# A change to a kernel

A Trainium2 kernel in raw Bass. Each change is traced through the code before it is run; then its result is given, and at the end why.

## The inputs

From the reference program:

~~~python
D_MODEL = 1024
BATCH = 1
SEQ = 512
DEPTH = 2
HEAD_DIM = 64
NSA_HEADS = 8
NSA_KV_HEADS = 2
NSA_GROUP = NSA_HEADS // NSA_KV_HEADS
SB_HEADS = 8
CMP_BLOCK = 32
CMP_STRIDE = 16
SLC_BLOCK = 64
SLC_TOPK = 16
WINDOW = 512
WIN_QBLOCK = 128
SLC_QCHUNK = 64
SB_QBLOCK = 128
D_FF = 2816
CONV_WIDTH = 3
ROPE_THETA = 10000.0
RMS_EPS = 1e-6
NEG_INF = -1e30
FORCE_BONUS = 1e4
NSA_WIDTH = NSA_HEADS * HEAD_DIM
KV_WIDTH = NSA_KV_HEADS * HEAD_DIM
SB_WIDTH = SB_HEADS * HEAD_DIM
IN_SPLITS = (NSA_WIDTH, 6 * KV_WIDTH, 3 * NSA_HEADS, 3 * SB_WIDTH, 2 * D_MODEL)
IN_WIDTH = sum(IN_SPLITS)
DEPTH_2 = 1
NA_HEADS = 8
NA_WIDTH = NA_HEADS * HEAD_DIM
NA_ROWS = 8
NA_COLS = 16
GRID_W = 64
DIL_PAIRS = ((128, 1), (512, 4), (2048, 16))
NB_GROUPS = len(DIL_PAIRS)
NB_HEADS_PER_GROUP = 4
NB_HEADS = NB_GROUPS * NB_HEADS_PER_GROUP
NB_WIDTH = NB_HEADS * HEAD_DIM
ALIBI_MAX_EXP = 8.0
LOCAL_QBLOCK = 64
N_IN = 3 * NA_WIDTH + 3 * NB_WIDTH + 2 * D_MODEL
NORM_EPS = 1e-6
def setup_inputs(seed=0):
    out = dict(first_inputs(seed))
    for name, value in second_inputs(seed + 1).items():
        if name != "x":
            out[name + "_2"] = value
    return out
def setup_inputs(seed=0):
    import zlib
    import numpy as np
    out = dict(_drawn_inputs(seed))
    spreads = {}
    factors = {'ck_pe': 28.492,
     'ck_b1': 48.519,
     'cv_pe': 4.859,
     'cv_b1': 7.888,
     'conv_b': 4.051,
     'g_post_ffn': 3.237,
     'ffn1_pre_g_2': 3.345,
     'ffn1_post_g_2': 4.931,
     'na_rpb_2': 2.773,
     'mix_post_g_2': 2.782,
     'ffn2_pre_g_2': 3.945,
     'ffn2_post_g_2': 5.8}
    for name, (base, spread) in spreads.items():
        noise = np.random.default_rng([zlib.crc32(name.encode()), seed]).standard_normal(out[name].shape)
        drawn = base * np.exp(spread * noise) if base else spread * noise
        out[name] = jnp.asarray(drawn.astype(out[name].dtype))
    for name, factor in factors.items():
        out[name] = (out[name] * factor).astype(out[name].dtype)
    return out
~~~

## The kernel

This version passes the check below. Parts that the changes do not touch are left out, as marked.

~~~python
import concourse.bass as bass
from concourse import mybir
from contextlib import ExitStack
import numpy as np
P = 128
T = 512
D = 1024
KT = D // P
TT = T // P
HD = 64
FF = 2816
FT = FF // P
FH = FT // 2
DEPTH = 2
# ... lines 15 to 19 left out
QSCALE = HD ** -0.5
NBH = 12
SLOPES = [float(np.exp2(np.float32(-8.0 * (h + 1.0) / NBH))) for h in range(NBH)]
UL = 70
VL = UL // 2
UNITS = DEPTH * UL + 111
TAB_DMAS = 64
def _columns(parts):
    cols, at = {}, 0
# ... lines 29 to 32 left out
CONST_COLS, CONST_N = _columns((("ident", P), ("negtri", P), ("causal", P), ("strictneg", P), ("strict01", P),
                                ("cmpadd", TT * NCMP), ("cmpmul", TT * NCMP), ("invfreq", 1), ("sinsign", 1)))
CONST2_COLS, CONST2_N = _columns((("dist0", 3 * P), ("dist1", P), ("dist2", P), ("namask", 3 * 32), ("sel", 2 * P)))
ORDER = (1, 4, 4)
BAND = 48
TOEP = 16 * BAND
WIN = 2 * P
NA_KIND, NA_COL, NA_V = (0, 1, 1, 2), (0, 8, 24, 32), ((0, 1), (4, 5), (5, 6), (2, 3))
V_COL = (0, 16, 32, 48, 8, 24, 40)
BAND_KEY, BAND_V = (0, 64, 192, 256), ((0, 1), (4, 5), (5, 6), (2, 3))
# ... lines 43 to 52 left out
        to, (at, n) = (c, CONST_COLS[name]) if name in CONST_COLS else (c2, CONST2_COLS[name])
# ... lines 54 to 78 left out
    sel = np.zeros((4, 2, P), np.float32)
# ... lines 80 to 83 left out
def build(nc, A, consts, consts2, toep, out):
# ... lines 85 to 89 left out
    with ctx:
        def sem(name):
            return ctx.enter_context(nc.semaphore(name))
        def keep(name, shape, dt=f32):
            return ctx.enter_context(nc.sbuf_tensor(name, shape, dt))
# ... lines 95 to 112 left out
        def C(name):
            at, n = CONST_COLS[name]
            return cst[:, at:at + n]
        ident = C("ident")
        class Region:
            def __enter__(self):
                self.stack = ExitStack()
                self.stack.__enter__()
                return self
            def get(self, name, shape, dt=f32):
                return self.stack.enter_context(nc.sbuf_tensor(name, shape, dt))
            def __exit__(self, *a):
                self.stack.__exit__(*a)
# ... lines 126 to 182 left out
                    gb = n.get("gb", [P, T])
        with Region() as r:
            with Region() as q:
                a2hi = q.get("a2hi", [P, FT, T], f32r)
# ... lines 187 to 223 stand in the diff
                    ga2 = n.get("ga2", [P, T])
                    gb2 = n.get("gb2", [P, T])
        with Region() as r:
            ostage = r.get("ostage", [P, TT, D])
        def C2(name):
            at, n = CONST2_COLS[name]
            return cst2[:, at:at + n]
        pair = [ctx.enter_context(nc.psum_tensor(f"pair{i}", [P, 2, 512], f32)) for i in range(4)]
        bank = [pair[i // 2][:, i % 2, :] for i in range(8)]
# ... lines 233 to 240 left out
        dve_read = sem("dve_read")
# ... lines 242 to 255 left out
        S = type("Named", (), SEMS)
# ... lines 257 to 259 left out
        NK, NA_ = len(NSA), len(NSA_SCORES)
        SBN = 4 * TT
        def sb_step(n):
            j = TT - 1 - n % TT
# ... lines 264 to 269 stand in the diff
        block = ctx.enter_context(nc.Block())
        w_in, w_in2 = A["w_in"], A["w_in_2"]
        @block.sync
        def _(sp):
            def unit(v, s, parts):
                sp.wait_ge(lo_ready, 2 * v + s + 1)
                for dst, src in parts:
                    sp.dma_start(dst, src).then_inc(w_loaded[s], 16)
            def wide(W, c0, s):
                src = W.rearrange("(k p) c -> p k c", p=P)[:, :, bass.ds(c0, 256)]
                dst = raw[:, s, :].rearrange("p (k c) -> p k c", k=8)
                return [(dst[:, 0:4], src[:, 0:4]), (dst[:, 4:8], src[:, 4:8])]
# ... lines 282 to 303 left out
            with sp.Fori(0, DEPTH) as l:
                v0 = l * VL
                W = w_in[l]
# ... lines 307 to 336 left out
            def na_tables(r):
                for h in range(8):
                    src = bass.AP(tensor=toep.tensor, offset=(15 * h + 7 - r) * TOEP, ap=[[BAND, 16], [TOEP, 8], [1, BAND]])
                    sp.dma_start(tab[16 * r:16 * r + 16, h], src).then_inc(S.tab_in, 16)
            def ffn(v, pre):
                with sp.Fori(0, FH) as i:
                    for s in range(2):
                        unit(v + i, s, twin(A[pre + "_w_gate_2"][0], (2 * i + s) * P, A[pre + "_w_up_2"][0], (2 * i + s) * P, s))
                with sp.Fori(0, KT) as m:
                    for s in range(2):
                        unit(v + FH + m, s, half_rows(A[pre + "_w_down_2"][0], m, s, s))
# ... lines 348 to 364 stand in the diff
            unit(v2 + 34, 1, wide(A["w_out_2"][0], 0, 1))
            unit(v2 + 35, 0, wide(A["w_out_2"][0], 256, 0))
            unit(v2 + 35, 1, wide(A["w_out_2"][0], 512, 1))
            unit(v2 + 36, 0, wide(A["w_out_2"][0], 768, 0))
# ... lines 369 to 390 left out
        def _(act):
            def upper(v, s, first=False):
                act.wait_ge(w_loaded[s], 32 * (v + 1))
                if not first:
                    act.wait_ge(tile_done, 4 * v + 2 * s - 2)
                act.activation(whi[:, s, :], raw[:, s, :], ACT.Copy).then_inc(hi_ready, 1)
            def tile(v, s, mt):
                act.wait_ge(tile_done, 4 * v + 2 * s + mt + 1)
# ... lines 399 to 480 left out
            with act.Fori(0, DEPTH) as l:
# ... lines 482 to 542 left out
                def nsa_exp(a):
# ... lines 544 to 548 left out
                    for hf in range(2):
                        o = act.activation(nP[:, a % 3, hf, 0:w], pair[a % 2][:, hf, 0:w], ACT.Exp,
                                           bias=nstat[:, 0, 2 * a + hf:2 * a + hf + 1], accum_out=nstat[:, 1, 2 * a + hf:2 * a + hf + 1])
# ... lines 552 to 601 left out
                with act.Fori(0, FH) as i:
                    for s in range(2):
                        v = v0 + 16 + i
                        f = 2 * i + s
                        for mt, dst in ((0, tg), (1, tu)):
# ... lines 607 to 610 left out
                            at = 176 * l + f + FT * mt
                            act.activation(dst[:, 0], bank[2 * s + mt][:, :], ACT.Identity,
                                           bias=convc[:, bass.ds(at + 132, 1)], scale=convc[:, bass.ds(at + 88, 1)]).then_inc(S.aff_done, 1)
# ... lines 614 to 624 left out
            def ffn2(u0, n, m, f0):
                if n > 4 * DEPTH:
                    pre_norm(n, m)
                with act.Fori(0, FH) as i:
                    for q in range(2):
# ... lines 630 to 633 left out
                        act.activation(tg[:, 0], bank[2 * s][:, :], ACT.Silu).then_inc(S.gelu_done, 1)
                        upper(v + 1, s)
                        act.wait_ge(S.act_mul, f + 1)
                        act.activation(a2hi[:, bass.ds(2 * i + q, 1)].rearrange("p o t -> p (o t)"), tu[:, 1], ACT.Copy).then_inc(S.act_hi_done, 1)
# ... lines 638 to 686 stand in the diff
                                   bank[2 * s][:, :].rearrange("p (l r) -> p r l", r=dil), ACT.Copy,
                                   scale=QSCALE if c == 0 else 1.0).then_inc(S.bqk_act, 1)
                else:
                    to = bv0[:, 0:2] if g == 0 else bv[:, g - 1, 0:2]
                    act.activation(to, bank[2 * s][:, :].rearrange("p (i c) -> p i c", i=2), ACT.Copy).then_inc(S.bqk_act, 1)
                upper(v + 1, s)
                if u == 0:
                    for h in range(4):
                        act.activation(dtab0[:, h], C2("dist0"), ACT.Copy, scale=-SLOPES[h])
                if u == 1:
                    for h in range(8):
                        o = act.activation(dtab[:, h], C2(f"dist{1 + h // 4}"), ACT.Copy, scale=-SLOPES[4 + h])
                    o.then_inc(S.dtab_set, 1)
                if u == 4:
                    act.wait_ge(S.bqk_dve, 3)
                    act.activation(bv0[0:HD, 4:7], bv0[HD:P, 0:3], ACT.Copy).then_inc(S.bqk_act, 1)
            def dil_exp(a):
                g, t, i, tiles = DIL[a]
                n = WIN // len(tiles) if g else WIN
                act.wait_ge(S.dil_biased, a + 1)
# ... lines 707 to 717 left out
            def back_in_order(u):
                dil = ORDER[u // 2]
                act.wait_ge(S.dil_pv, DIL_END[u])
                act.activation(ob[:, u].rearrange("p (l r) -> p r l", r=dil),
                               bank[6 + u % 2][:, :].rearrange("p (r l) -> p r l", r=dil), ACT.Copy).then_inc(S.ob_copied, 1)
# ... lines 723 to 726 left out
                dil_copy(a)
                if a - 1 in DIL_END:
                    back_in_order(DIL_END.index(a - 1))
# ... lines 730 to 746 stand in the diff
            ffn2(73, 12, 6, DEPTH * FT + FT)
            last = KT // 2 - 1
            with act.Fori(0, last) as i:
# ... lines 750 to 771 left out
        def _(dve):
            def tile(v, s, mt):
                dve.drain()
                dve.wait_ge(tile_done, 4 * v + 2 * s + mt + 1)
# ... lines 776 to 880 left out
            with dve.Fori(0, DEPTH) as l:
# ... lines 882 to 1019 left out
                with dve.Fori(0, FH) as i:
                    for s in range(2):
                        v = v0 + 16 + i
                        f = 2 * i + s
                        for mt, dst in ((0, tg), (1, tu)):
                            tile(v, s, mt)
                            at = 176 * l + f + FT * mt
# ... lines 1027 to 1044 left out
            def ffn2(u0, n, m, f0):
                if n > 4 * DEPTH:
                    pre_norm(n, m)
                with dve.Fori(0, FH) as i:
                    for q in range(2):
# ... lines 1050 to 1053 left out
                        dve.tensor_tensor(tu[:, 1], bank[2 * s + 1][:, :], tg[:, 0], ALU.mult).then_inc(S.act_mul, 1)
                        dve.drain().then_inc(dve_read, 1)
                        dve.wait_ge(S.act_hi_done, f + 1)
                        dve.tensor_tensor(a2lo[:, bass.ds(2 * i + q, 1)].rearrange("p o t -> p (o t)"), tu[:, 1],
                                          a2hi[:, bass.ds(2 * i + q, 1)].rearrange("p o t -> p (o t)").bitcast(f32), ALU.subtract).then_inc(S.act_ready, 1)
                dve.memset(acc[:, :], 0.0)
            ffn2(0, 8, 4, DEPTH * FT)
# ... lines 1061 to 1119 stand in the diff
                                      bank[2 * s + 1][:, :].rearrange("p (l r) -> p r l", r=dil),
                                      QSCALE if c == 0 else 1.0, None, ALU.mult).then_inc(S.bqk_dve, 1)
                else:
                    to = bv0[:, 2:4] if g == 0 else bv[:, g - 1, 2:4]
                    dve.tensor_copy(to, bank[2 * s + 1][:, :].rearrange("p (i c) -> p i c", i=2)).then_inc(S.bqk_dve, 1)
                dve.drain().then_inc(dve_read, 1)
                if u == 4:
                    dve.wait_ge(S.bqk_act, 3)
                    dve.tensor_copy(bv0[HD:P, 4:7], bv0[0:HD, 1:4]).then_inc(S.bqk_dve, 1)
            dve.wait_ge(S.dtab_set, 1)
            def dil_bias(a):
                g, t, i, tiles = DIL[a]
# ... lines 1132 to 1135 left out
                for hf in range(2):
                    for m, i in enumerate(tiles):
                        h = 2 * t + hf
                        col = 16 * g + 4 * h + i
                        at = BAND_KEY[i] - P * i + P
# ... lines 1141 to 1144 left out
            def dil_scale(a):
                g, t, i, tiles = DIL[a]
# ... lines 1147 to 1150 left out
                by = dil_cols(2, g, t, tiles).rearrange("p h (i o) -> p h i o", o=1).broadcast_to([P, 2, len(tiles), WIN // len(tiles)])
                dve.tensor_tensor(pr, pr, by, ALU.mult).then_inc(S.dil_scaled, 1)
            dil_bias(0)
            dil_bias(1)
            for a in range(ND):
                dil_scale(a)
                if a + 2 < ND:
# ... lines 1158 to 1187 stand in the diff
            out_proj(v2 + 34, 1, 11)
            post_norm(11, 1.0)
            ffn2(73, 12, 6, DEPTH * FT + FT)
            down(v2 + 47, 1, 13)
# ... lines 1192 to 1196 left out
        def _(pe):
# ... lines 1198 to 1225 left out
            H = (hh, hl)
            def two_tiles(v, s, inp=H, ready=None):
                ks = [(k, k) for k in range(KT)]
                dense(v, s, inp, KT, 256, [(2 * s, ks, 0), (2 * s + 1, ks, P)], ready)
# ... lines 1230 to 1236 left out
            def tokens_major(v, s, n, c0, outs, order=None):
                for i in range(TT):
                    b, at = outs(i)
# ... lines 1240 to 1244 left out
            def v_tiles(v, s, order=None):
                opened(v, s)
                for i, o in tokens_major(v, s, 256, 0, lambda i: (2 * s + i // 2, (i % 2) * 256), order):
                    if i % 2 == 1:
                        o.then_inc(tile_done, 1)
# ... lines 1250 to 1256 left out
            def h_tiles(m):
                return lambda k: pe.wait_ge(S.h_ready, KT * m + k + 1)
# ... lines 1259 to 1272 left out
            def add_zeros(b, start):
                return pe.matmul(bank[b][:, :].rearrange("p (a c) -> p a c", a=TT), zeros_bf[:, :],
                                 ident_bf[:, :].rearrange("p (o c) -> p o c", o=1).broadcast_to([P, TT, P]), start=start, stop=not start)
# ... lines 1276 to 1294 left out
            with pe.Fori(0, DEPTH) as l:
# ... lines 1296 to 1406 left out
                def z_scores(n):
# ... lines 1408 to 1410 left out
                    for hf in range(2):
                        rows = slice(hf * HD, (hf + 1) * HD)
# ... lines 1413 to 1469 left out
            def ffn2_up(u0, n, m):
                if n > 4 * DEPTH:
                    variance_of_x(n)
                with pe.Fori(0, FH) as i:
                    for q in range(2):
                        two_tiles(v2 + i + (u0 + q) // 2, (u0 + q) % 2, H, h_tiles(m) if q == 0 else None)
            ffn2_up(0, 8, 4)
# ... lines 1477 to 1501 stand in the diff
                    pe.wait_ge(S.na_biased, a - 1)
                for hf in range(2):
                    rows = slice(hf * HD, (hf + 1) * HD)
                    pe.matmul(pair[a % 2][:, hf, 0:WIN], aqT[rows, t, i * P:(i + 1) * P], akT[rows, t, 8 * NA_COL[i]:8 * NA_COL[i] + WIN], start=True, stop=False)
# ... lines 1506 to 1508 left out
                o.then_inc(S.na_scores, 1)
            def na_transpose(a):
# ... lines 1511 to 1513 left out
                for hf in range(2):
                    for b in range(2):
                        at = hf * WIN + b * P
                        o = pe.transpose(bank[4 + a % 2][:, at:at + P], aP[:, a % 3, hf, b * P:(b + 1) * P], ident)
                o.then_inc(S.na_transposed, 1)
            def na_values(a):
# ... lines 1520 to 1530 left out
                o.then_inc(S.na_pv, 1)
            na_score(0)
            na_score(1)
            pe.wait_ge(S.av_act, 4)
            pe.wait_ge(S.av_dve, 3)
            for a in range(-1, 16):
                if 2 <= a + 3 < 16:
                    na_score(a + 3)
                if a + 1 < 16:
# ... lines 1540 to 1623 stand in the diff
                gated(v2 + 27 + m, 1, (oahi, oalo), 4)
            gated(v2 + 34, 0, (obhi, oblo), 6)
            for i in range(4):
                two_tiles(v2 + 34 + (1 + i) // 2, (1 + i) % 2, (y2hi, y2lo), (lambda k: pe.wait_ge(S.y_ready, 8 * DEPTH + k + 1)) if i == 0 else None)
# ... lines 1628 to 1655 left out
~~~

## The check

Each version is built for the chip and then run in the instruction-level simulator with its race detector on. The run must end, and the outputs must be finite and agree with the reference within bounds. A version can fail by a data race, a semaphore race, a deadlock, NaN or inf, wrong values, a read of memory that it has not written, or a refusal by the build. The simulator fills memory that was never written with NaN and refuses most reads of bytes that still belong to an earlier tile. The race detector takes semaphore waits and drains, with what follows from them, as order. Queue order serves between TensorE's matmuls and transposes, except in the row-tile case below; on another engine it does not order a compute instruction's write after an earlier compute instruction's read, whatever the distance. It also counts as data races, when nothing orders them, two engines on one PSUM bank and 32-partition quadrant, reads included; two matmuls from different row tiles of one tiling mode into one bank and quadrant; and two Pool instructions in which different Q7 cores both read or both write the same 16 partitions, the cores being counted from each operand's start partition. A wait on an engine's compute instruction covers its earlier compute instructions. Most reads of SBUF or PSUM bytes last written under another tensor's name are refused, padding included.

## Change 1, to the kernel above

~~~diff
--- before.py
+++ after.py
@@ -187,37 +187,42 @@
                 a2lo = q.get("a2lo", [P, FT, T], f32r)
             with Region() as q:
                 cst2 = q.get("cst2", [P, CONST2_N])
+                with Region() as n:
+                    bqT = n.get("bqT", [P, 3, 2, T])
+                    bkT = n.get("bkT", [P, 3, 2, T])
+                    with Region() as m:
+                        bv0 = m.get("bv0", [P, 7, 4 * HD])
+                        bv = m.get("bv", [P, 2, TT, 4 * HD])
+                obhi = q.get("obhi", [P, 6, T], f32r)
+                oblo = q.get("oblo", [P, 6, T], f32r)
+                with Region() as n:
+                    aqT = n.get("aqT", [P, 4, T])
+                    akT = n.get("akT", [P, 4, T])
                 oahi = q.get("oahi", [P, 4, T], f32r)
                 oalo = q.get("oalo", [P, 4, T], f32r)
                 with Region() as n:
-                    aqT = n.get("aqT", [P, 4, T])
-                    akT = n.get("akT", [P, 4, T])
-                    avT = n.get("avT", [P, 4, T])
+                    ob = n.get("ob", [P, 6, T])
+                with Region() as n:
                     av = n.get("av", [P, 7, 8 * HD])
-                    tab = n.get("tab", [P, 8, 8, BAND])
-                    namask_bf = n.get("namask_bf", [P, 3, 32], bf16)
-                    aP = n.get("aP", [P, 3, 2, WIN])
-                    aPT = n.get("aPT", [P, 2, 2, WIN])
-                    astat = n.get("astat", [P, 3, 32])
-                with Region() as n:
-                    bqT = n.get("bqT", [P, 3, 2, T])
-                    bkT = n.get("bkT", [P, 3, 2, T])
-                    ob = n.get("ob", [P, 6, T])
-                    bstat = n.get("bstat", [P, 3, 48])
-                    lse = n.get("lse", [P, 48])
                     with Region() as m:
-                        bv0 = m.get("bv0", [P, 7, 4 * HD])
-                        bv = m.get("bv", [P, 2, TT, 4 * HD])
-                        dtab0 = m.get("dtab0", [P, 4, 3 * P])
-                        dtab = m.get("dtab", [P, 8, P])
-                        bP = m.get("bP", [P, 3, 2, WIN])
-                        bPT = m.get("bPT", [P, 2, 2, WIN])
+                        bstat = m.get("bstat", [P, 3, 48])
+                        lse = m.get("lse", [P, 48])
+                        with Region() as k:
+                            dtab0 = k.get("dtab0", [P, 4, 3 * P])
+                            dtab = k.get("dtab", [P, 8, P])
+                            bP = k.get("bP", [P, 3, 2, WIN])
+                            bPT = k.get("bPT", [P, 2, 2, WIN])
+                        with Region() as k:
+                            lseT = k.get("lseT", [4, 3, T])
+                            alp = k.get("alp", [4, 3, T])
+                            mz = k.get("mz", [4, 2, T])
                     with Region() as m:
-                        lseT = m.get("lseT", [4, 3, T])
-                        alp = m.get("alp", [4, 3, T])
-                        mz = m.get("mz", [4, 2, T])
-                obhi = q.get("obhi", [P, 6, T], f32r)
-                oblo = q.get("oblo", [P, 6, T], f32r)
+                        avT = m.get("avT", [P, 4, T])
+                        tab = m.get("tab", [P, 8, 8, BAND])
+                        namask_bf = m.get("namask_bf", [P, 3, 32], bf16)
+                        aP = m.get("aP", [P, 3, 2, WIN])
+                        aPT = m.get("aPT", [P, 2, 2, WIN])
+                        astat = m.get("astat", [P, 3, 32])
                 with Region() as n:
                     y2hi = n.get("y2hi", [P, KT, T], f32r)
                     y2lo = n.get("y2lo", [P, KT, T], f32r)
@@ -264,6 +269,8 @@
             return n // TT, j, T - j * P
         DIL = [(0, t, i, (i,)) for t in range(2) for i in range(TT)] + [(g, t, 2 * u, (2 * u, 2 * u + 1)) for g in (1, 2) for t in range(2) for u in range(2)]
         ND, DIL_END = len(DIL), (4, 8, 10, 12, 14, 16)
+        DIL_UNITS = [(DEPTH * VL + u // 2, u % 2) for u in range(38, 47)]
+        NA_UNITS = [(DEPTH * VL + u // 2, u % 2) for u in range(47, 53)]
         def dil_cols(k, g, t, tiles):
             by_head = bstat[:, k, 16 * g + 8 * t:16 * g + 8 * t + 8].rearrange("p (h i) -> p h i", i=TT)
             return by_head[:, :, tiles[0]:tiles[-1] + 1]
@@ -348,17 +355,15 @@
             ffn(v2, "ffn1")
             sp.wait_ge(tile_done, 2 * (DEPTH * UL + 38))
             sp.dma_start(cst2[:, :], consts2).then_inc(S.const2_in, 16)
+            W = w_in2[0]
+            for u, (v, s) in enumerate(DIL_UNITS):
+                unit(v, s, wide(W, 1536 + 768 * (u % 3) + 256 * (u // 3), s))
+            for u, (v, s) in enumerate(NA_UNITS):
+                unit(v, s, wide(W, (0, 1024, 512)[u // 2] + 256 * (u % 2), s))
             sp.wait_ge(S.toep_filled, 16)
+            sp.wait_ge(S.ob_ready, 6)
             for r in range(8):
                 na_tables(r)
-            W = w_in2[0]
-            for i, c0 in enumerate((0, 1024, 512)):
-                for s in range(2):
-                    unit(v2 + 19 + i, s, wide(W, c0 + 256 * s, s))
-            for g in range(3):
-                for c in range(3):
-                    u = 44 + 3 * g + c
-                    unit(v2 + u // 2, u % 2, wide(W, 1536 + 768 * c + 256 * g, u % 2))
             with sp.Fori(0, KT) as m:
                 unit(v2 + 26 + m, 1, gated(W, (m + 30) * P, A["w_branch_a_2"][0], 4, m, 1))
                 unit(v2 + 27 + m, 0, gated(W, (m + 38) * P, A["w_branch_b_2"][0], 6, m, 0))
@@ -638,49 +643,10 @@
             ffn2(0, 8, 4, DEPTH * FT)
             down(v2 + 11, 0, 9)
             pre_norm(10, 5)
-            for s in range(2):
-                tile(v2 + 19, s, 0)
-                act.activation(aqT[:, 2 * s].rearrange("p (i r c) -> p r i c", i=TT, r=8),
-                               bank[2 * s][:, :].rearrange("p (r i c) -> p r i c", i=TT, r=8), ACT.Copy, scale=QSCALE).then_inc(S.aqk_act, 1)
-                upper(v2 + 20, s)
-            for s in range(2):
-                tile(v2 + 20, s, 0)
-                act.activation(avT[:, 2 * s].rearrange("p (c r) -> p r c", r=8), bank[2 * s][:, :].rearrange("p (r c) -> p r c", r=8), ACT.Copy).then_inc(S.aqk_act, 1)
-                upper(v2 + 21, s)
-            for s in range(2):
-                tile(v2 + 21, s, 0)
-                act.activation(akT[:, 2 * s].rearrange("p (c r) -> p r c", r=8), bank[2 * s][:, :].rearrange("p (r c) -> p r c", r=8), ACT.Copy).then_inc(S.aqk_act, 1)
-                upper(v2 + 22, s)
-                if s == 0:
-                    for j in range(0, 7, 2):
-                        act.wait_ge(S.av_turned, j + 1)
-                        act.activation(av[:, j], bank[4 + j % 4][:, :], ACT.Copy).then_inc(S.av_act, 1)
-            def na_exp(a):
-                act.wait_ge(S.na_biased, a + 1)
-                for hf in range(2):
-                    o = act.activation(aP[:, a % 3, hf], aP[:, a % 3, hf], ACT.Exp, scale=-1.0,
-                                       bias=astat[:, 0, 2 * a + hf:2 * a + hf + 1], accum_out=astat[:, 1, 2 * a + hf:2 * a + hf + 1])
-                o.then_inc(S.na_exp, 1)
-            def na_copy(a):
-                act.wait_ge(S.na_transposed, a + 1)
-                if a >= 2:
-                    act.wait_ge(S.na_pv, a - 1)
-                act.activation(aPT[:, a % 2], bank[4 + a % 2][:, :].rearrange("p (h c) -> p h c", h=2), ACT.Copy).then_inc(S.na_copied, 1)
-            def na_upper(t):
-                act.wait_ge(S.na_pv, 4 * t + 4)
-                act.activation(oahi[:, t], bank[6 + t % 2][:, :], ACT.Copy).then_inc(S.na_ohi, 1)
-            na_exp(0)
-            for a in range(16):
-                if a + 1 < 16:
-                    na_exp(a + 1)
-                na_copy(a)
-                if a % 4 == 2 and a > 4:
-                    na_upper(a // 4 - 1)
-            na_upper(3)
             for u in range(9):
                 g, c = u // 3, u % 3
                 dil = ORDER[g]
-                v, s = v2 + (44 + u) // 2, u % 2
+                v, s = DIL_UNITS[u]
                 tile(v, s, 0)
                 if c < 2:
                     act.activation((bqT, bkT)[c][:, g, 0].rearrange("p (r l) -> p r l", r=dil),
@@ -730,17 +696,57 @@
             act.drain()
             act.activation(lse[:, :], bstat[:, 1, :], ACT.Ln).then_inc(S.ln_done, 1)
             back_in_order(5)
-            act.wait_ge(S.lseT_done, 1)
-            for g in range(3):
-                dil = ORDER[g]
-                o = act.activation(lseT[:, g].rearrange("p (l r) -> p r l", r=dil),
-                                   bank[g][0:4, :].rearrange("p (r l) -> p r l", r=dil), ACT.Copy)
-            o.then_inc(S.lseT_ready, 1)
-            act.wait_ge(S.mx_ready, 1)
-            act.activation(alp[:, :, :], alp[:, :, :], ACT.Exp).then_inc(S.aexp_done, 1)
-            for t in range(6):
+            def alpha_upper(t):
                 act.wait_ge(S.alpha_used, t + 1)
                 act.activation(obhi[:, t], ob[:, t], ACT.Copy).then_inc(S.ob_hi, 1)
+            for u, (v, s) in enumerate(NA_UNITS):
+                tile(v, s, 0)
+                if u < 2:
+                    act.activation(aqT[:, 2 * u].rearrange("p (i r c) -> p r i c", i=TT, r=8),
+                                   bank[2 * s][:, :].rearrange("p (r i c) -> p r i c", i=TT, r=8), ACT.Copy, scale=QSCALE).then_inc(S.aqk_act, 1)
+                else:
+                    to = (avT, akT)[u // 2 - 1][:, 2 * (u % 2)]
+                    act.activation(to.rearrange("p (c r) -> p r c", r=8), bank[2 * s][:, :].rearrange("p (r c) -> p r c", r=8), ACT.Copy).then_inc(S.aqk_act, 1)
+                upper(v + 1, s)
+                if u == 0:
+                    act.wait_ge(S.lseT_done, 1)
+                    for g in range(3):
+                        dil = ORDER[g]
+                        o = act.activation(lseT[:, g].rearrange("p (l r) -> p r l", r=dil),
+                                           bank[4 + g][0:4, :].rearrange("p (r l) -> p r l", r=dil), ACT.Copy)
+                    o.then_inc(S.lseT_ready, 1)
+                if u == 1:
+                    act.wait_ge(S.mx_ready, 1)
+                    act.activation(alp[:, :, :], alp[:, :, :], ACT.Exp).then_inc(S.aexp_done, 1)
+                if 2 <= u < 5:
+                    alpha_upper(2 * u - 4)
+                    alpha_upper(2 * u - 3)
+                if u == 4:
+                    for j in range(0, 7, 2):
+                        act.wait_ge(S.av_turned, j + 1)
+                        act.activation(av[:, j], bank[4 + j % 4][:, :], ACT.Copy).then_inc(S.av_act, 1)
+            def na_exp(a):
+                act.wait_ge(S.na_biased, a + 1)
+                for hf in range(2):
+                    o = act.activation(aP[:, a % 3, hf], aP[:, a % 3, hf], ACT.Exp, scale=-1.0,
+                                       bias=astat[:, 0, 2 * a + hf:2 * a + hf + 1], accum_out=astat[:, 1, 2 * a + hf:2 * a + hf + 1])
+                o.then_inc(S.na_exp, 1)
+            def na_copy(a):
+                act.wait_ge(S.na_transposed, a + 1)
+                if a >= 2:
+                    act.wait_ge(S.na_pv, a - 1)
+                act.activation(aPT[:, a % 2], bank[4 + a % 2][:, :].rearrange("p (h c) -> p h c", h=2), ACT.Copy).then_inc(S.na_copied, 1)
+            def na_upper(t):
+                act.wait_ge(S.na_pv, 4 * t + 4)
+                act.activation(oahi[:, t], bank[6 + t % 2][:, :], ACT.Copy).then_inc(S.na_ohi, 1)
+            na_exp(0)
+            for a in range(16):
+                if a + 1 < 16:
+                    na_exp(a + 1)
+                na_copy(a)
+                if a % 4 == 2 and a > 4:
+                    na_upper(a // 4 - 1)
+            na_upper(3)
             with act.Fori(0, KT) as m:
                 merge(v2 + 26 + m, 1, y2hi[:, bass.ds(m, 1)].rearrange("p o t -> p (o t)"), (ga2, gb2), 8 * DEPTH + m)
             out_proj(v2 + 34, 1, 11)
@@ -1061,59 +1067,10 @@
             down(v2 + 11, 0, 9)
             post_norm(9, 0.5)
             pre_norm(10, 5)
-            dve.wait_ge(S.const2_in, 16)
-            dve.tensor_copy(namask_bf[:, :, :], C2("namask").rearrange("p (a c) -> p a c", a=3)).then_inc(S.namask_set, 1)
-            for s in range(2):
-                tile(v2 + 19, s, 1)
-                dve.tensor_scalar(aqT[:, 2 * s + 1].rearrange("p (i r c) -> p r i c", i=TT, r=8),
-                                  bank[2 * s + 1][:, :].rearrange("p (r i c) -> p r i c", i=TT, r=8), QSCALE, None, ALU.mult).then_inc(S.aqk_dve, 1)
-                dve.drain().then_inc(dve_read, 1)
-            for s in range(2):
-                tile(v2 + 20, s, 1)
-                dve.tensor_copy(avT[:, 2 * s + 1].rearrange("p (c r) -> p r c", r=8), bank[2 * s + 1][:, :].rearrange("p (r c) -> p r c", r=8)).then_inc(S.aqk_dve, 1)
-                dve.drain().then_inc(dve_read, 1)
-            for s in range(2):
-                tile(v2 + 21, s, 1)
-                dve.tensor_copy(akT[:, 2 * s + 1].rearrange("p (c r) -> p r c", r=8), bank[2 * s + 1][:, :].rearrange("p (r c) -> p r c", r=8)).then_inc(S.aqk_dve, 1)
-                dve.drain().then_inc(dve_read, 1)
-                if s == 0:
-                    for j in range(1, 7, 2):
-                        dve.wait_ge(S.av_turned, j + 1)
-                        dve.tensor_copy(av[:, j], bank[4 + j % 4][:, :]).then_inc(S.av_dve, 1)
-            dve.wait_ge(S.tab_in, 16 * TAB_DMAS)
-            def na_bias(a):
-                t, i = a // TT, a % TT
-                off = NA_COL[i] - 16 * i + 16
-                dve.wait_ge(S.na_scores, a + 1)
-                if a >= 3:
-                    dve.wait_ge(S.na_transposed, a - 2)
-                for hf in range(2):
-                    o = dve.tensor_tensor_reduce(aP[:, a % 3, hf].rearrange("p (c r) -> p c r", r=8), pair[a % 2][:, hf, 0:WIN].rearrange("p (c r) -> p c r", r=8),
-                                                 tab[:, 2 * t + hf, :, off:off + 32].rearrange("p r c -> p c r"), -1.0, 3e38, ALU.add, ALU.min, astat[:, 0, 2 * a + hf:2 * a + hf + 1])
-                o.then_inc(S.na_biased, 1)
-            def na_scale(a):
-                dve.wait_ge(S.na_exp, a + 1)
-                dve.reciprocal(astat[:, 2, 2 * a:2 * a + 2], astat[:, 1, 2 * a:2 * a + 2])
-                dve.drain()
-                for hf in range(2):
-                    o = dve.tensor_scalar(aP[:, a % 3, hf], aP[:, a % 3, hf], astat[:, 2, 2 * a + hf:2 * a + hf + 1], None, ALU.mult)
-                o.then_inc(S.na_scaled, 1)
-            def na_lower(t):
-                dve.wait_ge(S.na_ohi, t + 1)
-                dve.tensor_tensor(oalo[:, t], bank[6 + t % 2][:, :], oahi[:, t].bitcast(f32), ALU.subtract).then_inc(S.na_ofree, 1)
-            na_bias(0)
-            na_bias(1)
-            for a in range(16):
-                na_scale(a)
-                if a + 2 < 16:
-                    na_bias(a + 2)
-                if a % 4 == 3 and a > 4:
-                    na_lower(a // 4 - 1)
-            na_lower(3)
             for u in range(9):
                 g, c = u // 3, u % 3
                 dil = ORDER[g]
-                v, s = v2 + (44 + u) // 2, u % 2
+                v, s = DIL_UNITS[u]
                 tile(v, s, 1)
                 if c < 2:
                     dve.tensor_scalar((bqT, bkT)[c][:, g, 1].rearrange("p (r l) -> p r l", r=dil),
@@ -1158,30 +1115,79 @@
                     dil_bias(a + 2)
             dve.wait_ge(S.ln_done, 1)
             dve.tensor_tensor(lse[:, :], lse[:, :], bstat[:, 0, :], ALU.subtract).then_inc(S.lse_ready, 1)
-            dve.wait_ge(S.lseT_ready, 1)
-            dve.tensor_tensor(mz[:, 0], lseT[:, 0], lseT[:, 1], ALU.max)
-            dve.drain()
-            dve.tensor_tensor(mz[:, 0], mz[:, 0], lseT[:, 2], ALU.max)
-            dve.drain()
-            for g in range(3):
-                o = dve.tensor_tensor(alp[:, g], lseT[:, g], mz[:, 0], ALU.subtract)
-            o.then_inc(S.mx_ready, 1)
-            dve.wait_ge(S.aexp_done, 1)
-            dve.tensor_tensor(mz[:, 1], alp[:, 0], alp[:, 1], ALU.add)
-            dve.drain()
-            dve.tensor_tensor(mz[:, 1], mz[:, 1], alp[:, 2], ALU.add)
-            dve.drain()
-            dve.reciprocal(mz[:, 0], mz[:, 1])
-            dve.drain()
-            for g in range(3):
-                o = dve.tensor_tensor(alp[:, g], alp[:, g], mz[:, 0], ALU.mult)
-            o.then_inc(S.alpha_ready, 1)
-            dve.wait_ge(S.ob_copied, 6)
-            for t in range(6):
+            def alpha_lower(t):
                 dve.wait_ge(S.alpha_b, t + 1)
-                dve.tensor_tensor(ob[:, t], ob[:, t], bank[t % 2][:, :], ALU.mult).then_inc(S.alpha_used, 1)
+                dve.tensor_tensor(ob[:, t], ob[:, t], bank[4 + t % 2][:, :], ALU.mult).then_inc(S.alpha_used, 1)
                 dve.wait_ge(S.ob_hi, t + 1)
                 dve.tensor_tensor(oblo[:, t], ob[:, t], obhi[:, t].bitcast(f32), ALU.subtract).then_inc(S.ob_ready, 1)
+            for u, (v, s) in enumerate(NA_UNITS):
+                tile(v, s, 1)
+                if u < 2:
+                    dve.tensor_scalar(aqT[:, 2 * u + 1].rearrange("p (i r c) -> p r i c", i=TT, r=8),
+                                      bank[2 * s + 1][:, :].rearrange("p (r i c) -> p r i c", i=TT, r=8), QSCALE, None, ALU.mult).then_inc(S.aqk_dve, 1)
+                else:
+                    to = (avT, akT)[u // 2 - 1][:, 2 * (u % 2) + 1]
+                    dve.tensor_copy(to.rearrange("p (c r) -> p r c", r=8), bank[2 * s + 1][:, :].rearrange("p (r c) -> p r c", r=8)).then_inc(S.aqk_dve, 1)
+                dve.drain().then_inc(dve_read, 1)
+                if u == 0:
+                    dve.wait_ge(S.lseT_ready, 1)
+                    dve.tensor_tensor(mz[:, 0], lseT[:, 0], lseT[:, 1], ALU.max)
+                    dve.drain()
+                    dve.tensor_tensor(mz[:, 0], mz[:, 0], lseT[:, 2], ALU.max)
+                    dve.drain()
+                    for g in range(3):
+                        o = dve.tensor_tensor(alp[:, g], lseT[:, g], mz[:, 0], ALU.subtract)
+                    o.then_inc(S.mx_ready, 1)
+                if u == 1:
+                    dve.wait_ge(S.aexp_done, 1)
+                    dve.tensor_tensor(mz[:, 1], alp[:, 0], alp[:, 1], ALU.add)
+                    dve.drain()
+                    dve.tensor_tensor(mz[:, 1], mz[:, 1], alp[:, 2], ALU.add)
+                    dve.drain()
+                    dve.reciprocal(mz[:, 0], mz[:, 1])
+                    dve.drain()
+                    for g in range(3):
+                        o = dve.tensor_tensor(alp[:, g], alp[:, g], mz[:, 0], ALU.mult)
+                    o.then_inc(S.alpha_ready, 1)
+                    dve.wait_ge(S.ob_copied, 6)
+                if 2 <= u < 5:
+                    alpha_lower(2 * u - 4)
+                    alpha_lower(2 * u - 3)
+                if u == 4:
+                    dve.tensor_copy(namask_bf[:, :, :], C2("namask").rearrange("p (a c) -> p a c", a=3)).then_inc(S.namask_set, 1)
+                    for j in range(1, 7, 2):
+                        dve.wait_ge(S.av_turned, j + 1)
+                        dve.tensor_copy(av[:, j], bank[4 + j % 4][:, :]).then_inc(S.av_dve, 1)
+            dve.wait_ge(S.tab_in, 16 * TAB_DMAS)
+            def na_bias(a):
+                t, i = a // TT, a % TT
+                off = NA_COL[i] - 16 * i + 16
+                dve.wait_ge(S.na_scores, a + 1)
+                if a >= 3:
+                    dve.wait_ge(S.na_transposed, a - 2)
+                for hf in range(2):
+                    o = dve.tensor_tensor_reduce(aP[:, a % 3, hf].rearrange("p (c r) -> p c r", r=8), pair[a % 2][:, hf, 0:WIN].rearrange("p (c r) -> p c r", r=8),
+                                                 tab[:, 2 * t + hf, :, off:off + 32].rearrange("p r c -> p c r"), -1.0, 3e38, ALU.add, ALU.min, astat[:, 0, 2 * a + hf:2 * a + hf + 1])
+                o.then_inc(S.na_biased, 1)
+            def na_scale(a):
+                dve.wait_ge(S.na_exp, a + 1)
+                dve.reciprocal(astat[:, 2, 2 * a:2 * a + 2], astat[:, 1, 2 * a:2 * a + 2])
+                dve.drain()
+                for hf in range(2):
+                    o = dve.tensor_scalar(aP[:, a % 3, hf], aP[:, a % 3, hf], astat[:, 2, 2 * a + hf:2 * a + hf + 1], None, ALU.mult)
+                o.then_inc(S.na_scaled, 1)
+            def na_lower(t):
+                dve.wait_ge(S.na_ohi, t + 1)
+                dve.tensor_tensor(oalo[:, t], bank[6 + t % 2][:, :], oahi[:, t].bitcast(f32), ALU.subtract).then_inc(S.na_ofree, 1)
+            na_bias(0)
+            na_bias(1)
+            for a in range(16):
+                na_scale(a)
+                if a + 2 < 16:
+                    na_bias(a + 2)
+                if a % 4 == 3 and a > 4:
+                    na_lower(a // 4 - 1)
+            na_lower(3)
             with dve.Fori(0, KT) as m:
                 merged(v2 + 26 + m, 1, 8 * DEPTH + m, y2hi[:, bass.ds(m, 1)].rearrange("p o t -> p (o t)"),
                        y2lo[:, bass.ds(m, 1)].rearrange("p o t -> p (o t)"), (ga2, gb2))
@@ -1477,25 +1483,100 @@
             down(v2 + 11, 0, a2hi, a2lo, FT * (DEPTH + 1))
             variance(9)
             variance_of_x(10)
-            for s in range(2):
-                two_tiles(v2 + 19, s, H, h_tiles(5) if s == 0 else None)
-            for s in range(2):
-                two_tiles(v2 + 20, s)
-            two_tiles(v2 + 21, 0)
-            pe.wait_ge(S.aqk_act, 4)
-            pe.wait_ge(S.aqk_dve, 4)
-            for j in range(7):
-                if j >= 4:
-                    pe.wait_ge((S.av_act, S.av_dve)[j % 2], (j - 4) // 2 + 1)
-                for f in range(4):
-                    o = pe.transpose(bank[4 + j % 4][:, f * P:(f + 1) * P], avT[:, f, 8 * V_COL[j]:8 * V_COL[j] + P], ident)
-                o.then_inc(S.av_turned, 1)
-            two_tiles(v2 + 21, 1)
+            def place(dil):
+                def at(t, k, i):
+                    if dil == 1:
+                        return t[:, k, i * P:(i + 1) * P]
+                    by = t[:, k].rearrange("p (l r) -> p r l", r=dil)
+                    return by[:, i * dil // TT:(i + 1) * dil // TT, :]
+                return at
+            for u, (v, s) in enumerate(DIL_UNITS):
+                g, c = u // 3, u % 3
+                if c < 2:
+                    two_tiles(v, s, H, h_tiles(5) if u == 0 else None)
+                else:
+                    v_tiles(v, s, place(ORDER[g]))
+            pe.wait_ge(S.bqk_act, 10)
+            pe.wait_ge(S.bqk_dve, 10)
+            def dil_score(a):
+                g, t, i, tiles = DIL[a]
+                if a >= 2:
+                    pe.wait_ge(S.dil_biased, a - 1)
+                for m, i in enumerate(tiles):
+                    k0, n = (BAND_KEY[i], WIN) if g == 0 else (P * i, P)
+                    for hf in range(2):
+                        rows = slice(hf * HD, (hf + 1) * HD)
+                        o = pe.matmul(pair[a % 2][:, hf, m * P:m * P + n], bqT[rows, g, t, i * P:(i + 1) * P], bkT[rows, g, t, k0:k0 + n], start=True, stop=True)
+                o.then_inc(S.dil_scores, 1)
+            def dil_transpose(a):
+                if a >= 2:
+                    pe.wait_ge(S.dil_copied, a - 1)
+                pe.wait_ge(S.dil_scaled, a + 1)
+                for hf in range(2):
+                    for b in range(2):
+                        at = hf * WIN + b * P
+                        o = pe.transpose(bank[4 + a % 2][:, at:at + P], bP[:, a % 3, hf, b * P:(b + 1) * P], ident)
+                o.then_inc(S.dil_transposed, 1)
+            def dil_values(a):
+                g, t, i0, tiles = DIL[a]
+                u = 2 * g + t
+                if i0 == 0:
+                    if u >= 2:
+                        pe.wait_ge(S.ob_copied, u - 1)
+                    add_zeros(6 + u % 2, True)
+                pe.wait_ge(S.dil_copied, a + 1)
+                for b in range(2):
+                    i = i0 if g == 0 else tiles[b]
+                    for hf in range(2):
+                        cols_ = slice((2 * t + hf) * HD, (2 * t + hf + 1) * HD)
+                        vt = bv0[:, BAND_V[i][b], cols_] if g == 0 else bv[:, g - 1, i, cols_]
+                        o = pe.matmul(bank[6 + u % 2][hf * HD:(hf + 1) * HD, i * P:(i + 1) * P], vt, bPT[:, a % 2, hf, b * P:(b + 1) * P],
+                                      start=False, stop=i == TT - 1 and b == 1)
+                o.then_inc(S.dil_pv, 1)
+            dil_score(0)
+            dil_score(1)
+            for a in range(-1, ND):
+                if 2 <= a + 3 < ND:
+                    dil_score(a + 3)
+                if a + 1 < ND:
+                    dil_transpose(a + 1)
+                if a >= 0:
+                    dil_values(a)
+            def grid(ap):
+                return ap.rearrange("p (r c) -> p r c", r=8)
+            def alpha_spread(t):
+                if t >= 2:
+                    pe.wait_ge(S.alpha_used, t - 1)
+                pe.matmul(bank[4 + t % 2][:, :], C2("sel")[0:4, (t % 2) * P:(t % 2 + 1) * P], alp[:, t // 2], start=True, stop=True).then_inc(S.alpha_b, 1)
+            pe.wait_ge(S.dil_biased, ND)
+            for u, (v, s) in enumerate(NA_UNITS):
+                two_tiles(v, s)
+                if u == 0:
+                    pe.wait_ge(S.lse_ready, 1)
+                    pe.wait_ge(S.dil_copied, ND)
+                    pe.wait_ge(S.ob_copied, 5)
+                    for g in range(3):
+                        for i in range(TT):
+                            o = pe.transpose(bank[4 + g][0:4, i * P:(i + 1) * P],
+                                             lse[:, 16 * g:16 * g + 16].rearrange("p (h i) -> p i h", i=TT)[:, i], ident)
+                    o.then_inc(S.lseT_done, 1)
+                if u == 2:
+                    pe.wait_ge(S.alpha_ready, 1)
+                if 2 <= u < 5:
+                    alpha_spread(2 * u - 4)
+                    alpha_spread(2 * u - 3)
+                if u == 4:
+                    pe.wait_ge(S.alpha_used, 6)
+                    pe.wait_ge(S.ob_copied, 6)
+                    for j in range(7):
+                        if j >= 4:
+                            pe.wait_ge((S.av_act, S.av_dve)[j % 2], (j - 4) // 2 + 1)
+                        for f in range(4):
+                            o = pe.transpose(bank[4 + j % 4][:, f * P:(f + 1) * P], avT[:, f, 8 * V_COL[j]:8 * V_COL[j] + P], ident)
+                        o.then_inc(S.av_turned, 1)
             pe.wait_ge(S.aqk_act, 6)
             pe.wait_ge(S.aqk_dve, 6)
             pe.wait_ge(S.namask_set, 1)
-            def grid(ap):
-                return ap.rearrange("p (r c) -> p r c", r=8)
             def na_score(a):
                 t, i = a // TT, a % TT
                 if a >= 2:
@@ -1540,84 +1621,9 @@
                     na_transpose(a + 1)
                 if a >= 0:
                     na_values(a)
-            def place(dil):
-                def at(t, k, i):
-                    if dil == 1:
-                        return t[:, k, i * P:(i + 1) * P]
-                    by = t[:, k].rearrange("p (l r) -> p r l", r=dil)
-                    return by[:, i * dil // TT:(i + 1) * dil // TT, :]
-                return at
             pe.wait_ge(S.na_biased, 16)
-            for u in range(9):
-                g, c = u // 3, u % 3
-                v, s = v2 + (44 + u) // 2, u % 2
-                if c < 2:
-                    two_tiles(v, s)
-                else:
-                    v_tiles(v, s, place(ORDER[g]))
-            pe.wait_ge(S.bqk_act, 10)
-            pe.wait_ge(S.bqk_dve, 10)
-            def dil_score(a):
-                g, t, i, tiles = DIL[a]
-                if a >= 2:
-                    pe.wait_ge(S.dil_biased, a - 1)
-                for m, i in enumerate(tiles):
-                    k0, n = (BAND_KEY[i], WIN) if g == 0 else (P * i, P)
-                    for hf in range(2):
-                        rows = slice(hf * HD, (hf + 1) * HD)
-                        o = pe.matmul(pair[a % 2][:, hf, m * P:m * P + n], bqT[rows, g, t, i * P:(i + 1) * P], bkT[rows, g, t, k0:k0 + n], start=True, stop=True)
-                o.then_inc(S.dil_scores, 1)
-            def dil_transpose(a):
-                if a >= 2:
-                    pe.wait_ge(S.dil_copied, a - 1)
-                elif a == 0:
-                    pe.wait_ge(S.na_copied, 16)
-                pe.wait_ge(S.dil_scaled, a + 1)
-                for hf in range(2):
-                    for b in range(2):
-                        at = hf * WIN + b * P
-                        o = pe.transpose(bank[4 + a % 2][:, at:at + P], bP[:, a % 3, hf, b * P:(b + 1) * P], ident)
-                o.then_inc(S.dil_transposed, 1)
-            def dil_values(a):
-                g, t, i0, tiles = DIL[a]
-                u = 2 * g + t
-                if i0 == 0:
-                    if u >= 2:
-                        pe.wait_ge(S.ob_copied, u - 1)
-                    else:
-                        pe.wait_ge(S.na_ofree, 3 + u)
-                    add_zeros(6 + u % 2, True)
-                pe.wait_ge(S.dil_copied, a + 1)
-                for b in range(2):
-                    i = i0 if g == 0 else tiles[b]
-                    for hf in range(2):
-                        cols_ = slice((2 * t + hf) * HD, (2 * t + hf + 1) * HD)
-                        vt = bv0[:, BAND_V[i][b], cols_] if g == 0 else bv[:, g - 1, i, cols_]
-                        o = pe.matmul(bank[6 + u % 2][hf * HD:(hf + 1) * HD, i * P:(i + 1) * P], vt, bPT[:, a % 2, hf, b * P:(b + 1) * P],
-                                      start=False, stop=i == TT - 1 and b == 1)
-                o.then_inc(S.dil_pv, 1)
-            dil_score(0)
-            dil_score(1)
-            for a in range(-1, ND):
-                if 2 <= a + 3 < ND:
-                    dil_score(a + 3)
-                if a + 1 < ND:
-                    dil_transpose(a + 1)
-                if a >= 0:
-                    dil_values(a)
-            pe.wait_ge(S.lse_ready, 1)
-            for g in range(3):
-                for i in range(TT):
-                    o = pe.transpose(bank[g][0:4, i * P:(i + 1) * P],
-                                     lse[:, 16 * g:16 * g + 16].rearrange("p (h i) -> p i h", i=TT)[:, i], ident)
-            o.then_inc(S.lseT_done, 1)
-            pe.wait_ge(S.lseT_ready, 1)
+            pe.wait_ge(S.na_ofree, 4)
             gated(v2 + 26, 1, (oahi, oalo), 4)
-            pe.wait_ge(S.alpha_ready, 1)
-            for t in range(6):
-                if t >= 2:
-                    pe.wait_ge(S.alpha_used, t - 1)
-                pe.matmul(bank[t % 2][:, :], C2("sel")[0:4, (t % 2) * P:(t % 2 + 1) * P], alp[:, t // 2], start=True, stop=True).then_inc(S.alpha_b, 1)
             pe.wait_ge(S.ob_ready, 6)
             with pe.Fori(0, KT - 1) as m:
                 gated(v2 + 27 + m, 0, (obhi, oblo), 6)
~~~

### Trace

1. The diff, hunk by hunk.
   - Regions: `obhi`/`oblo` now share bytes with `bqT`/`bkT`; `oahi`/`oalo` with `aqT`/`akT` and `bv0`/`bv`; `av` with `ob`; `avT`, `tab`, `aP` with the dilated stage's scratch.
   - Lists: `DIL_UNITS` are units 38..46, `NA_UNITS` are 47..52.
   - SP: `cst2` DMA, nine dilated loads, six NA loads, then `toep_filled`, a new `ob_ready >= 6`, `na_tables`, and the gated loads.
   - ACT: the dilated stage comes first, then the NA units with the alpha work interleaved, then NA attention.
   - DVE: the same reorder; `dve.wait_ge(S.const2_in, 16)` disappears.
   - PE: the same reorder; lse transposes go to banks 4..6, alpha spreads to banks 4 and 5, and `na_ofree >= 4` comes before `gated`.

2. Layout in bytes after `cst2`.
   - `bqT` 0..12288, `bkT` ..24576, `bv0` ..31744, `bv` ..39936.
   - `obhi`/`oblo` 0..24576; `aqT`/`akT` and `oahi`/`oalo` 24576..40960.
   - `ob` 40960..53248; `av` 40960..55296.
   - `bstat` 55296..55872, `lse` ..56064, `dtab0` ..62208, `dtab` ..66304, `bP` ..72448, `bPT` ..76544.
   - `lseT` 56064..62208, `alp` ..68352, `mz` ..72448.
   - `avT` 55296..63488, `tab` ..75776, and `astat` ends at 86592.
   - The old layout gave 49152 to the four outputs, of which only `obhi`/`oblo` lay on top of either attention stage's buffers, and it ended at 89856, so the new one does not grow.

3. Does `oahi[:, t]` destroy an `aqT` slice still needed? They are the same 2048 bytes per t. `na_upper(t)` waits for `na_pv >= 4t+4`, and the scores reading slice t are a = 4t..4t+3, all earlier on PE. `oalo[:, t]` over `akT[:, t]` follows `na_ohi`. Closed.

4. Is `ob` dead when `av` is written? PE waits for `alpha_used >= 6` before turning, which covers DVE's `oblo` reads for t = 0..4. The read for t = 5 clashes with `av[:, 5]`. For j = 5 PE waits for `av_dve >= 1`, an instruction after that read, and DVE waits for `av_turned >= 6`. ACT's read of `ob[:, 5]` is covered by DVE's `ob_hi >= 6`. Closed.

5. Is `avT` written over live `lse`, `lseT` or `alp`? `avT[:, 0]` by ACT at u = 2 follows `mx_ready` (`lseT` reads) and the tile wait (PE's `lse` transposes). `avT[:, 3]` by DVE at u = 3 takes 1280 bytes of `alp[:, 0]`. The spreads for t = 0, 1 precede unit u = 3 on PE, and `tile` waits for that unit. Closed. PE reads all of `avT` at u = 4: `alpha_used` 6 follows DVE's evictions, and DVE's `ob_hi >= 5` follows ACT's. Closed.

6. PSUM. The lse transposes into banks 4..6 follow `dil_copied >= 16` and `ob_copied >= 5`. Turning into banks 4..7 follows `alpha_used` 6 and `ob_copied` 6. The dilated stage's first use of banks 4..7 follows `bqk_act >= 10` and `bqk_dve >= 10`; each engine makes nine increments plus one at u == 4. `dil_biased >= 16` frees banks 0..3. Closed.

7. Who orders the reads of `cst2`? SP issues `sp.dma_start(cst2[:, :], consts2).then_inc(S.const2_in, 16)`. Before the change DVE waited for `const2_in`, and everything in the dilated stage followed from DVE's NA work. That wait is removed and no added line restores it. The first reader is now ACT at dilated u = 0: `act.activation(dtab0[:, h], C2("dist0"), ACT.Copy, ...)`. The waits before it are:
   - `tile(v, s, 0)`, a PE count;
   - `upper(v + 1, s)`, which waits for `w_loaded[0]` and `tile_done`.

8. Could `w_loaded` stand in for `const2_in`? The weight DMAs are issued after the `cst2` DMA on SP's queue. The Trainium skill's DMA page says completion is not FIFO per issuing engine, and that only the full count on the transfer's own semaphore shows that its data landed. SP itself waits for `lo_ready`, not for `const2_in`. A weight load's count therefore orders nothing about `cst2`.

   The ACT, DVE and SP lines from the `cst2` DMA to this read are printed, apart from the helper bodies. An unconditional wait placed earlier on ACT would block, since the DMA is issued only after `tile_done >= 2 * (DEPTH * UL + 38)`. The Pool code and `opened` are left out; nothing printed supplies the edge. The read of `dist0` races with the DMA write. The reads of `dist1`, `dist2`, `sel` and `namask` have the same gap.

9. Next, the new SP wait. Relative to v2, the NA units are (23,1), (24,0), (24,1), (25,0), (25,1), (26,0). ACT calls `upper(v + 1, s)` after each:
   - u = 0 needs (24,1), u = 1 needs (25,0), u = 2 needs (25,1), u = 3 needs (26,0). All are in SP's NA loads.
   - u = 4 is unit (25,1) and needs (26,1), that is `w_loaded[1] >= 32 * (v2 + 27)`.

   Is (26,1) loaded by then? It is the first `gated` load, at m = 0 in the `sp.Fori` behind `sp.wait_ge(S.ob_ready, 6)`. The loads before it bring slot 1 only to 32 * (v2 + 26).

10. Does `ob_ready` reach 6 without ACT passing that point? The sixth increment is in DVE's `alpha_lower(5)`, which waits for `ob_hi >= 6`. ACT gives that in `alpha_upper(5)`, printed after `upper(v + 1, s)` in the same u = 4 trip. At that moment `ob_ready` is 4. ACT waits for SP's load, SP for DVE's `ob_ready`, and DVE for ACT's `ob_hi`. The cycle holds on every schedule, so this is a second, certain fault.

11. Ranking. The unordered `cst2` read is met at dilated unit 38, right after the first dilated projection. The cycle is reached only at unit 51, after the whole dilated attention. The race detector judges order by waits, so the read is a fault even if the DMA lands early. The version is forecast to fail first with a data race on `cst2` between SP's DMA and ACT's `dist0` read. Should that read go unreported, the run would hang at unit 51.

Verdict before the run: it fails with a data race (chance of passing: 2 in 100).

### Result

The version deadlocked.

~~~text
DeadlockException: Deadlock detected!
simulate(): machine quiescent with 13 timeline(s) still parked — deadlock:
  Core 0: ACT waits for SP, SP waits for DVE, DVE waits for ACT.
  The program has branches, so an instruction said to be still to come may never run.
  Core 0: ACT is stuck at I-2638 (EventSemaphore, just before kernel.py:401): w_loaded1 (Sem101) is 3072 and must be >= 3104. SP I-621 (DMACopy, kernel.py:284) would add 16, but comes 68 instructions after I-539, where SP is stuck; 9 more instructions would add to it.
  Core 0: SP is stuck at I-539 (DMACopy, kernel.py:347): ob_ready (Sem217) is 4 and must be >= 6. DVE I-4931 (TensorTensor, kernel.py:1122) would add 1, but DVE is stuck at it; 1 more instruction
~~~

## Trying a fix

Steps 9 and 10 found this. ACT's 3104 is 32 * (v2 + 27) with v2 = 70; SP holds `ob_ready` at 4. ACT needs `alpha_upper(4)` and `alpha_upper(5)` before `upper`; SP's wait protects `tab` and stays. The dropped `const2_in` edge of step 7 is restored on ACT.

~~~diff
--- before.py
+++ after.py
@@ -658,4 +658,5 @@
                 upper(v + 1, s)
                 if u == 0:
+                    act.wait_ge(S.const2_in, 16)
                     for h in range(4):
                         act.activation(dtab0[:, h], C2("dist0"), ACT.Copy, scale=-SLOPES[h])
@@ -708,5 +709,4 @@
                     to = (avT, akT)[u // 2 - 1][:, 2 * (u % 2)]
                     act.activation(to.rearrange("p (c r) -> p r c", r=8), bank[2 * s][:, :].rearrange("p (r c) -> p r c", r=8), ACT.Copy).then_inc(S.aqk_act, 1)
-                upper(v + 1, s)
                 if u == 0:
                     act.wait_ge(S.lseT_done, 1)
@@ -722,4 +722,5 @@
                     alpha_upper(2 * u - 4)
                     alpha_upper(2 * u - 3)
+                upper(v + 1, s)
                 if u == 4:
                     for j in range(0, 7, 2):
~~~

At u = 4 ACT now supplies `ob_hi` 5 and 6 before it asks for (26,1), so DVE brings `ob_ready` to 6 and SP reaches that load. PE needs each moved `upper` only two units later. The `const2_in` wait follows the tile that lets SP issue the DMA, and DVE and PE inherit it through `dtab_set` and `alpha_ready`. The NA stage was never reached in the failing run, so a hidden reuse race there is the main risk; passing is likely. Chance of passing: 83 in 100.

The patched version passed the check.

The pass confirms the order as patched; it was not run on a chip. The cycle is cured. Only u = 4 needed the move, but `upper` now trails the softmax work at u = 0 to 3 as well. The `const2_in` wait was not tested alone. "SP holds `ob_ready` at 4" is wrong: DVE raises it. "The NA stage was never reached" is too: ACT stood at NA unit u = 4, before NA attention.

## Why change 1 failed

The rule is in the code: a wait must not sit in front of work that its own increment needs. Before the change no `ob_ready` wait stood ahead of these loads on SP: the tables went out ahead of both attention stages' loads. The failing kernel would hang on a chip too (not run): the Trainium skill's page on debugging hangs lists unsatisfiable semaphore waits among the causes.

The trace in hindsight. Step 11 went wrong. Steps 9 and 10 had the cycle, with the right counts, and called it certain on every schedule. Step 11 then put the `cst2` read first because it is met earlier, assuming that the detector would report it. The run got past `C2("dist0")` and the message names only the deadlock.

Step 7 is right that the wait on `const2_in` is gone and that no added line restores it. Step 8 goes too far in saying that a weight load's count orders nothing about `cst2`. The Trainium skill's DMA page says that a semaphore increment lands only after every earlier write from its DMA engine. `upper(v + 1, s)` waits for loads issued after the `cst2` DMA on the same queue. Where both transfers spread over all 16 engines, as their 128 partitions suggest, the full count covers the `cst2` write. So the race was not established, and the run reported none. The patched version's wait on `const2_in` names the transfer itself and does not rest on that spread. Whether the cycle's cure alone would pass, or be reported as a race, is not run.

Step 2 misadds: the four old outputs take 24576 + 16384 = 40960 bytes, not 49152; the conclusion stands.

To carry over. When a new wait goes into a load queue to protect reused bytes, list every load behind it and check that no engine needs one of them before work on which the awaited increment depends, directly or through another engine. A cycle that holds on every schedule is certain; put an earlier read ahead of it in a forecast only after checking what the counts of the later loads already cover.
